# A change to a kernel

A Trainium2 kernel in Tile. Each change is traced through the code before it is run; then its result is given, and at the end why.

## The inputs

From the reference program:

~~~python
D_MODEL = 1024
BATCH = 1
SEQ = 4096
DEPTH = 1
CHUNK = 64
MEM_LEN = 256
D_MIX = D_MODEL
HEAD_DIM = 64
SSM_WIDTH = D_MIX // 2
SSM_HEADS = SSM_WIDTH // HEAD_DIM
SSM_GROUPS = 2
SSM_STATE = 128
CONV_WIDTH = 4
CONV_DIM = SSM_WIDTH + 2 * SSM_GROUPS * SSM_STATE
SSM_IN = CONV_DIM + SSM_WIDTH + SSM_HEADS
RWKV_WIDTH = D_MIX // 4
RWKV_HEADS = RWKV_WIDTH // HEAD_DIM
DECAY_LORA = 64
AAA_LORA = 64
RWKV_IN = 4 * RWKV_WIDTH + DECAY_LORA + AAA_LORA
XATTN_WIDTH = D_MIX - SSM_WIDTH - RWKV_WIDTH
XATTN_HEADS = XATTN_WIDTH // HEAD_DIM
XATTN_IN = 2 * XATTN_WIDTH
IN_WIDTH = SSM_IN + RWKV_IN + XATTN_IN
NORM_EPS = 1e-6
LNX_EPS = 64e-5
L2_EPS = 1e-12
kernel_name = "hymba_ssd_rwkv7_memxattn_trunk"
_first_inputs = setup_inputs
_narrow_inputs = setup_inputs
~~~

The reference program's inputs, by name, type and shape:

~~~text
x: float32 [1, 4096, 1024]
mem: float32 [1, 256, 1024]
mem_norm_w: float32 [1024]
w_mem_kv: float32 [1024, 512]
pre_norm_w: float32 [1, 1024]
w_in: float32 [1, 1024, 3208]
conv_w: float32 [1, 4, 1024]
conv_b: float32 [1, 1024]
dt_bias: float32 [1, 8]
a_log: float32 [1, 8]
d_skip: float32 [1, 8]
ssm_norm_w: float32 [1, 512]
shift_mu: float32 [1, 1152]
w0: float32 [1, 256]
w2: float32 [1, 64, 256]
a0: float32 [1, 256]
a2: float32 [1, 64, 256]
k_k: float32 [1, 256]
k_a: float32 [1, 256]
r_k: float32 [1, 4, 64]
lnx_w: float32 [1, 256]
lnx_b: float32 [1, 256]
w_out: float32 [1, 1024, 1024]
post_norm_w: float32 [1, 1024]
~~~

## The kernel

This version passes the check below. Parts that the changes do not touch are left out, as marked.

~~~python
from contextlib import ExitStack
import concourse.bass as bass
import concourse.tile as tile
from concourse import mybir
from concourse._compat import with_exitstack
F32 = mybir.dt.float32
F32R = mybir.dt.float32r
BF16 = mybir.dt.bfloat16
AF = mybir.ActivationFunctionType
ALU = mybir.AluOpType
AX = mybir.AxisListType
P = 128
D = 1024
KB = D // P
NT = 256
NPT = NT // P
C_DT = 1536
C_RW = 1544
C_XQ = C_RW + 1152
C_XG = C_XQ + 256
EXPM05 = 0.6065306597126334
@with_exitstack
# ... lines 23 to 28 left out
):
    nc = tc.nc
    phases = dbg["phases"] if dbg else "ABC"
    S = x.shape[1]
    NS = S // NT
    x2, out2, w2d, wo2d = x[0], out[0], w_in[0], w_out[0]
    v, s, g, te, sy = nc.vector, nc.scalar, nc.gpsimd, nc.tensor, nc.sync
    const = ctx.enter_context(tc.tile_pool(name="const", bufs=1))
    hp = ctx.enter_context(tc.tile_pool(name="hp", bufs=2))
    ps = ctx.enter_context(tc.tile_pool(name="ps", bufs=1, space=bass.MemoryType.PSUM))
    wc_pool = ctx.enter_context(tc.tile_pool(name="wc", bufs=2, side="right"))
    dram = ctx.enter_context(tc.tile_pool(name="dram", bufs=1, space=bass.MemoryType.DRAM))
    def psum(tag, bufs):
        return ps.tile([P, 512], F32, name="ps_" + tag, tag=tag, bufs=bufs)
    ps_tr = lambda: psum("tr", 2)
    ps_pj = lambda: psum("pj", 2)
    ones = const.tile([P, P], F32, name="ones")
    v.memset(ones, 1.0)
    ident = const.tile([P, P], F32, name="ident")
    g.affine_select(out=ident, in_=ones, pattern=[[1, P]], compare_op=ALU.is_equal,
                    fill=0.0, base=0, channel_multiplier=-1)
    mhalf = const.tile([P, 32], F32, name="mhalf")
# ... lines 51 to 53 left out
    def load_w(src, c0, w, scale, stp, bufs=2):
        hi, lo = w
        n = hi.shape[2]
        for kq in range(4):
            st = stp[:, kq * 2:kq * 2 + 2, :] if hasattr(stp, "bitcast") else stp.tile([P, 2, 256], F32, name="w_st", tag="wst", bufs=bufs)
            sy.dma_start(out=st[:, :, 0:n], in_=src[kq * 2 * P:(kq + 1) * 2 * P, c0:c0 + n].rearrange("(k p) c -> p k c", p=P))
            if scale is not None:
                for k in range(2):
                    ki = kq * 2 + k
                    sc = scale[:, ki:ki + 1]
                    s.activation(out=hi[:, ki, :], in_=st[:, k, 0:n], func=AF.Copy, scale=sc)
                    v.scalar_tensor_tensor(out=lo[:, ki, :], in0=st[:, k, 0:n], scalar=sc, in1=hi[:, ki, :].bitcast(F32),
                                           op0=ALU.mult, op1=ALU.subtract)
            else:
                ks = slice(kq * 2, kq * 2 + 2)
                s.copy(out=hi[:, ks, :], in_=st[:, :, 0:n])
                v.tensor_tensor(out=lo[:, ks, :], in0=st[:, :, 0:n], in1=hi[:, ks, :].bitcast(F32), op=ALU.subtract)
            yield
    def wtile(pool, n, tag):
        return (pool.tile([P, KB, n], F32R, name="w_hi", tag=tag + "h"),
                pool.tile([P, KB, n], F32R, name="w_lo", tag=tag + "l"))
    def blocks(w):
        return [(w[0][:, :, b_ * P:(b_ + 1) * P], w[1][:, :, b_ * P:(b_ + 1) * P]) for b_ in range(w[0].shape[2] // P)]
    def weave(*streams, until=None):
        live = [[e[0], e[1], 0, e[2] if len(e) > 2 else 0] for e in streams]
        while live and (until is None or any(e[0] is until for e in live)):
            cur = min(live, key=lambda e: (e[2] + 0.5) / e[1])
            try:
                with tc.high_priority(offset=cur[3]) if cur[3] else ExitStack():
                    next(cur[0])
                cur[2] += 1
            except StopIteration:
                live.remove(cur)
        return [e[0] for e in live]
    def new_hT():
        return (hp.tile([P, KB, NT], F32R, name="hh", tag="hh"), hp.tile([P, KB, NT], F32R, name="hl", tag="hl"))
    def load_hT(i, hT):
        for n_ in range(2):
            sy.dma_start(out=hT[n_].bitcast(F32), in_=hTd[i][:, n_])
        yield
    def row_rstd(src, junk, rs, n_):
        s.activation(out=junk, in_=src, func=AF.Square, accum_out=rs)
        g.tensor_scalar(out=rs, in0=rs, scalar1=1.0 / n_, scalar2=1e-6, op0=ALU.mult, op1=ALU.add)
        g.tensor_tensor(out=rs, in0=rs, in1=mhalf[:, 0:1], op=ALU.pow)
    def split_T(src, hT, t):
        for half in range(2):
            pt = ps_tr()
            for q in range(4):
                k = half * 4 + q
                te.transpose(pt[:, q * P:(q + 1) * P], src[:, k * P:(k + 1) * P], ident)
            ks, tsl = slice(half * 4, half * 4 + 4), slice(t * P, (t + 1) * P)
            ptv = pt.rearrange("p (k c) -> p k c", c=P)
            s.copy(out=hT[0][:, ks, tsl], in_=ptv)
            v.tensor_tensor(out=hT[1][:, ks, tsl], in0=ptv, in1=hT[0][:, ks, tsl].bitcast(F32), op=ALU.subtract)
            yield
    def proj_cm(w, hT, outp, step=24):
        n = 0
        for k in range(KB):
            for (a, b) in ((w[0], hT[0]), (w[0], hT[1]), (w[1], hT[0])):
                te.matmul(outp, lhsT=a[:, k, :], rhs=b[:, k, :], start=(n == 0), stop=(n == 3 * KB - 1))
                n += 1
                if n % step == 0:
                    yield
    def proj_tm(w, hT, t, ncol, outp, step=24):
        tsl = slice(t * P, (t + 1) * P)
        n = 0
        for k in range(KB):
            for (a, b) in ((hT[0], w[0]), (hT[0], w[1]), (hT[1], w[0])):
                te.matmul(outp, lhsT=a[:, k, tsl], rhs=b[:, k, 0:ncol], start=(n == 0), stop=(n == 3 * KB - 1))
                n += 1
                if n % step == 0:
                    yield
    def chain(*gens):
        for gen in gens:
            yield from gen
    def drain(gen):
        for _ in gen:
            pass
    hTd = [dram.tile([P, 2, KB, NT], F32, name=f"hTd{i}") for i in range(NS)]
    ysT = [dram.tile([P, 4, NT], F32, name=f"ysT{i}") for i in range(NS)]
    yrT = [dram.tile([P, 2, NT], F32, name=f"yrT{i}") for i in range(NS)]
    def phase_a():
        a_l, a_r = ExitStack(), ExitStack()
        as1 = a_r.enter_context(tc.tile_pool(name="as1", bufs=1, side="right"))
        wA_pool = a_r.enter_context(tc.tile_pool(name="wA", bufs=2, side="right"))
        ac = a_l.enter_context(tc.tile_pool(name="ac", bufs=1, reuse_waits="tile"))
        prw = ac.tile([P, D], F32, name="prw")
        triu = ac.tile([P, P], F32, name="triu")
        g.affine_select(out=triu, in_=ones, pattern=[[1, P]], compare_op=ALU.is_ge,
                        fill=0.0, base=0, channel_multiplier=-1)
        H = 8
        def build_hT(i, hT, store=True):
            for t in range(NPT):
                j = i * NPT + t
                xt = as1.tile([P, D], F32, name="xt", tag="xt", bufs=2)
# ... lines 149 to 151 left out
                junk = as1.tile([P, D], BF16, name="junk", tag="junk")
                rs = as1.tile([P, 1], F32, name="rs", tag="rs", bufs=2)
# ... lines 154 to 162 left out
        def store_hT(i, hT):
            for n_ in range(2):
                sy.dma_start(out=hTd[i][:, n_], in_=hT[n_].bitcast(F32))
# ... lines 166 to 170 left out
        bc8 = ac.tile([P, 3, 8], F32, name="bc8")
        negA = ac.tile([P, 8], F32, name="negA")
        nw = ac.tile([P, 512], F32, name="nw")
        dtw = as1.tile([P, KB, 8], F32, name="dtw", tag="th")
        hx = new_hT()
        with tc.tile_pool(name="wst0", bufs=1, reuse_waits="tile") as wst0:
# ... lines 177 to 190 left out
        prow = as1.tile([P, 2, NT + 3], F32, name="prow", tag="ux0")[:, 0, 0:P]
# ... lines 192 to 203 left out
        prm["all"] = const.tile([P, r0], F32, name="pcol")
        cwh = const.tile([P, 40], F32, name="cwh")
        def params():
            pps = ps_tr()
            te.transpose(pps[:, 0:r0], prow[0:r0, :], ident[0:r0, 0:r0])
            s.copy(out=prm["all"], in_=pps[:, 0:r0])
            v.tensor_scalar(out=cwh[:, 0:32], in0=col("cw"), scalar1=0.5, scalar2=None, op0=ALU.mult)
            v.tensor_scalar(out=cwh[:, 32:40], in0=col("cb"), scalar1=0.5, scalar2=None, op0=ALU.mult)
            s.activation(out=negA, in_=bc8[:, 1, :], func=AF.Exp)
            v.tensor_scalar(out=negA, in0=negA, scalar1=-1.0, scalar2=None, op0=ALU.mult)
            v.tensor_scalar(out=nw, in0=nw, scalar1=0.5, scalar2=None, op0=ALU.mult)
        aw = a_l.enter_context(tc.tile_pool(name="aw", bufs=1, reuse_waits="tile"))
        halo = ac.tile([P, 8, 3], F32, name="halo")
        v.memset(halo, 0.0)
        st0 = aw.tile([P, 512], F32, name="prev", tag="prev", bufs=2)
        g.memset(st0, 0.0)
        state = {"prev": st0}
        def stage1(i, hT, r):
            r["zs"] = []
            dtr = as1.tile([P, NPT, 8], F32, name="dtr", tag="dtr", bufs=2)
            for t in range(NPT):
                zst = ac.tile([P, 512], F32, name="zs", tag="zs", bufs=3)
                for gz in range(2):
                    pz = ps_pj()
                    yield from proj_tm(wz[gz], hT, t, 260, pz[:, 0:260])
                    tz = as1.tile([P, 256], F32, name="tz", tag="tz", bufs=2)
# ... lines 230 to 239 left out
            for gq in (2, 3, 0, 1):
# ... lines 241 to 245 left out
                ux = as1.tile([P, 2, NT + 3], F32, name=f"ux{gq}", tag=f"ux{gq}")
# ... lines 247 to 250 left out
                cc = aw.tile([P, 2, NT], F32, name=f"cc{gq}", tag=f"cc{gq}", bufs=1 if gq < 2 else 2)
# ... lines 252 to 259 left out
                th = as1.tile([P, 2, NT], F32, name="th", tag="th")
# ... lines 261 to 266 left out
        def dt_path(i, dtr, r):
            T16 = lambda nm, b=1, p_=as1: p_.tile([P, NPT, 8], F32, name=nm, tag=nm, bufs=b)
# ... lines 269 to 296 left out
            acT = as1.tile([16, P], F32, name="acT", tag="acT", bufs=2)
            s.copy(out=acT, in_=pat[0:16, 0:P])
            rowd = dram.tile([16, P], F32, name=f"rowd{i}")
            sy.dma_start(out=rowd, in_=acT)
            Rs = []
            for c in range(NPT):
                R = aw.tile([P, 8, P], F32, name="R", tag="R", bufs=2)
# ... lines 304 to 309 left out
        def stage2(i, r):
            q = [{} for _ in range(NPT)]
            def decay(c):
                R, acs = r["R"][c], r["acs"][:, c, :]
                last = R[:, :, P - 1:P].rearrange("p h o -> p (h o)")
                cd = aw.tile([P, 8], F32, name="cd", tag="cd", bufs=2)
                s.activation(out=cd, in_=last, func=AF.Exp)
                de = aw.tile([P, 8], F32, name="de", tag="de", bufs=2)
# ... lines 318 to 324 left out
            def tmaj(c):
# ... lines 326 to 333 left out
                xst = aw.tile([P, 512], F32, name="xst", tag="xst", bufs=2)
                s.copy(out=xst, in_=px)
                btm = aw.tile([P, 256], F32, name="btm", tag="btm")
                s.copy(out=btm, in_=pb[:, 0:256])
                xdt = aw.tile([P, 512], F32, name="xdt", tag="xdt")
                v.tensor_tensor(out=h3(xdt), in0=h3(xst), in1=b3(r["dt"][:, c, :]), op=ALU.mult)
                xde = aw.tile([P, 512], F32, name="xde", tag="xde")
# ... lines 341 to 343 left out
            def gram(c):
                cs = slice(c * P, (c + 1) * P)
                bt, ct, R = r["xbc"][0], r["xbc"][1], r["R"][c]
                pg = psum("g", 1)
                for gr in range(2):
                    te.matmul(pg[:, gr * P:(gr + 1) * P], lhsT=bt[:, gr, cs], rhs=ct[:, gr, cs], start=True, stop=True)
                for gr in range(2):
                    v.tensor_tensor(out=R[:, gr * 4:gr * 4 + 4, :], in0=R[:, gr * 4:gr * 4 + 4, :],
                                    in1=pg[:, gr * P:(gr + 1) * P].unsqueeze(1).broadcast_to([P, 4, P]), op=ALU.mult)
            def yoff(c):
# ... lines 354 to 359 left out
                nprev = aw.tile([P, 512], F32, name="prev", tag="prev", bufs=2)
                g.tensor_tensor(out=h3(nprev), in0=h3(prev), in1=b3(q[c]["cd"]), op=ALU.mult)
                y = aw.tile([P, 512], F32, name="y", tag="y")
# ... lines 363 to 366 left out
            def states(c):
                pst, nprev = psum("st", 1), state["prev"]
                for gr in range(2):
                    te.matmul(pst[:, gr * 256:gr * 256 + 256], lhsT=q[c]["btm"][:, gr * P:(gr + 1) * P],
                              rhs=q[c]["xde"][:, gr * 256:gr * 256 + 256], start=True, stop=True)
                v.tensor_tensor(out=nprev, in0=nprev, in1=pst, op=ALU.add)
            def ydiag(c):
# ... lines 374 to 380 left out
                sq = aw.tile([P, 2], F32, name="sq", tag="sq", bufs=2)
# ... lines 382 to 390 left out
            def yout(c):
                y = q[c]["y"]
                py = ps_tr()
                for b_ in range(4):
                    te.transpose(py[:, b_ * P:(b_ + 1) * P], y[:, b_ * P:(b_ + 1) * P], ident)
                yT = aw.tile([P, 4, P], F32, name="yT", tag="yT")
                s.copy(out=yT.rearrange("p b t -> p (b t)"), in_=py)
                sy.dma_start(out=ysT[i][:, :, c * P:(c + 1) * P], in_=yT)
# ... lines 399 to 422 left out
        hT = hT0
# ... lines 424 to 437 left out
    def phase_b(a_tail, a_l):
        b_l, b_r = ExitStack(), ExitStack()
        right = lambda nm, n_: b_r.enter_context(tc.tile_pool(name=nm, bufs=n_, side="right", reuse_waits="tile"))
# ... lines 441 to 444 left out
        wsb = ws_s.enter_context(tc.tile_pool(name="wsb", bufs=2, side="right", reuse_waits="tile"))
        C = 64
        NC_ = NT // C
        NPC = 2 * NC_
        wr, wk = (wtile(wc_pool, 256, "wc") for _ in range(2))
        wlat, wv, wg = wtile(wcB, P, "wl"), wtile(wcB, 256, "wv"), wtile(wcB, 256, "wg")
        def load_b():
            for c_, w_ in ((1024, wlat), (256, wk), (0, wr), (512, wv), (768, wg)):
                yield from load_w(w2d, C_RW + c_, w_, None, wsb)
        hT0 = new_hT()
        drain(load_hT(0, hT0))
        wl = bs.tile([P, 256], F32, name="wl", tag="tt", bufs=2)
        sy.dma_start(out=wl[0:64, :], in_=w2[0])
        sy.dma_start(out=wl[64:128, :], in_=a2[0])
        wlh, wll = bs.tile([P, 256], F32R, name="wlh"), bs.tile([P, 256], F32R, name="wll")
        s.copy(out=wlh, in_=wl)
        v.tensor_tensor(out=wll, in0=wl, in1=wlh.bitcast(F32), op=ALU.subtract)
        hsel = bs.tile([P, 2], F32, name="hsel")
        for h in range(2):
            v.tensor_reduce(out=hsel[:, h:h + 1], in_=ident[:, h * 64:h * 64 + 64], axis=AX.X, op=ALU.add)
        hones = bs.tile([P, P], F32, name="hones")
# ... lines 466 to 468 left out
        smask = bs.tile([P, NC_, C + 1], F32, name="smask")
        v.memset(smask, 1.0)
        v.memset(smask[:, :, 0:1], 0.0)
        lw = bs.tile([P, 2, NC_, C + 1], F32, name="lw")
        v.memset(lw, 0.0)
        mu = col("mu")
        omu = bs.tile([P, 9], F32, name="omu")
        v.tensor_scalar(out=omu, in0=mu, scalar1=-1.0, scalar2=1.0, op0=ALU.mult, op1=ALU.add)
        cm = bs.tile([P, 9], F32, name="cm")
        v.memset(cm, 0.0)
        def scaled(nm, src, m_, a_, pool=bs):
            t_ = pool.tile([P, 2], F32, name=nm)
            v.tensor_scalar(out=t_, in0=col(src), scalar1=m_, scalar2=a_, op0=ALU.mult, op1=ALU.add)
            return t_
        w0h, a0h = scaled("w0h", "w0", 0.5, 0.0), scaled("a0h", "a0", 0.5, 0.0)
        kah, kai = scaled("kah", "ka", 0.5, 0.0), scaled("kai", "ka", -0.5, 1.0)
        B2 = lambda nm, b=1, p_=bs: p_.tile([P, 2, NT], F32, name=nm, tag=nm, bufs=b)
        ch = lambda t_: t_.rearrange("p b (c t) -> p b c t", t=C)
        def shifted(hT, ws, m0, nm, mid=None, pool=None, at=0):
# ... lines 488 to 495 left out
            us = (pool or bs).tile([P, nb, NT], F32, name=nm, tag=nm, bufs=2 if nm == "tt" else 1)
            tt = bs.tile([P, 2, NT], F32, name="tt", tag="tt", bufs=2)
# ... lines 498 to 504 left out
        def stage1(i, hT, res):
# ... lines 506 to 508 left out
            lath = bs.tile([P, NT], F32R, name="lath", tag="lath")
            latl = bs.tile([P, NT], F32R, name="latl", tag="latl")
# ... lines 511 to 513 left out
            E1 = o_.tile([P, 2, NC_, C + 1], F32, name="E1", tag="E1")
            rho = bs.tile([P, 16], F32, name="rho", tag="rho")
            AR = o_.tile([P, 2, NC_, 2, C], F32, name="AR", tag="AR")
            BK = o_.tile([P, 2, NC_, 2, C], F32, name="BK", tag="BK")
            e_in, e_ex, e_ng = E1[:, :, :, 1:], E1[:, :, :, 0:C], lw[:, :, :, 1:]
            def lora():
                pls = (ps_tr(), ps_pj())
                for b_ in range(2):
                    for n_, (a, b) in enumerate(((wlh, lath), (wlh, latl), (wll, lath))):
                        for h, pl in enumerate(pls):
                            hs = slice(h * 64, h * 64 + 64)
                            te.matmul(pl[:, b_ * NT:(b_ + 1) * NT], lhsT=a[hs, b_ * P:(b_ + 1) * P], rhs=b[hs, :],
                                      start=(n_ == 0), stop=(n_ == 2))
                for pl, th, bias in ((pls[0], thw, w0h), (pls[1], tha, a0h)):
                    for b_ in range(2):
                        s.activation(out=th[:, b_, :], in_=pl[:, b_ * NT:(b_ + 1) * NT], func=AF.Tanh, scale=0.5,
                                     bias=bias[:, b_:b_ + 1])
# ... lines 531 to 540 left out
            m = bs.tile([P, 2, NT], F32, name="m", tag="tt", bufs=2)
# ... lines 542 to 547 left out
            def norm():
                pss = ps_tr()
                for b_ in range(2):
                    te.matmul(pss[:, b_ * NT:(b_ + 1) * NT], lhsT=hones, rhs=sq[:, b_, :], start=True, stop=True)
                v.transpose(out=rhx.rearrange("p a b -> p (a b)"), in_=pss)
                g.tensor_scalar(out=rho, in0=rhx[:, :, 0], scalar1=2.0, scalar2=1e-24, op0=ALU.mult, op1=ALU.max)
                g.tensor_tensor(out=rho, in0=rho, in1=mhalf[:, 0:16], op=ALU.pow)
# ... lines 555 to 566 left out
            def unit():
                v.transpose(out=rhx, in_=rho.unsqueeze(2).broadcast_to([P, 16, 32]))
                v.tensor_tensor(out=kkn, in0=kkn, in1=rhx.rearrange("p (b a) c -> p b (a c)", b=2), op=ALU.mult)
                rk = B2("sq")
                rks.append(rk)
                for b_ in range(2):
                    v.scalar_tensor_tensor(out=rk[:, b_, :], in0=r[:, b_, :], scalar=col("rk")[:, b_:b_ + 1], in1=k[:, b_, :],
# ... lines 574 to 582 left out
            def bonus():
                pb = ps_tr()
                for b_ in range(2):
                    te.matmul(pb[:, b_ * NT:(b_ + 1) * NT], lhsT=hones, rhs=rks[0][:, b_, :], start=True, stop=True)
                v.tensor_tensor(out=bv, in0=vv, in1=pb.rearrange("p (b t) -> p b t", b=2), op=ALU.mult)
            gg = yield from shifted(hT, wg, 6, "ug", mid=bonus, pool=o_)
            tg = bs.tile([P, 2, NT], F32, name="tt", tag="tt", bufs=2)
            s.activation(out=tg, in_=gg, func=AF.Tanh, scale=0.5)
            v.scalar_tensor_tensor(out=gg, in0=tg, scalar=1.0, in1=gg, op0=ALU.add, op1=ALU.mult)
            res.update(v=vv, bv=bv, sg=gg)
        r0_ = {}
        weave((a_tail, 10), (chain(load_b(), stage1(0, hT0, r0_)), 48))
        ws_s.close()
        a_l.close()
        left = lambda nm: b_l.enter_context(tc.tile_pool(name=nm, bufs=1, reuse_waits="tile"))
        bo.append(left("bo1"))
        bw = left("bw")
        lm = bw.tile([P, 2], F32, name="lm")
        idv = ident.rearrange("p (a b) -> p a b", b=2)
        for n_ in range(2):
            v.tensor_reduce(out=lm[:, n_:n_ + 1], in_=idv[:, :, n_], axis=AX.X, op=ALU.add)
        hm = bw.tile([P, 1], F32, name="hm")
        v.tensor_reduce(out=hm, in_=ident.rearrange("p (a b) -> p a b", b=64)[:, :, 0:32], axis=AX.XY, op=ALU.add)
        amask = bw.tile([P, P], F32, name="amask")
        mk = bw.tile([P, 256], F32, name="mk", tag="t512", bufs=2)
# ... lines 608 to 614 left out
        nct = bw.tile([P, 16, 32], F32, name="nct")
        v.memset(nct, 0.0)
        pw = bw.tile([P, NPC, 32], F32, name="pw")
        v.memset(pw, 0.0)
        lwh, lbh = scaled("lwh", "lw", 0.5, 0.0, bw), scaled("lbh", "lb", 0.5, 0.0, bw)
        st0 = bw.tile([P, 2, C], F32, name="ST", tag="ST", bufs=4)
        v.memset(st0, 0.0)
        state = {"ST": st0}
        def stage2(i, r):
            AR, BK, E1 = r["AR"], r["BK"], r["E1"]
            AT = bw.tile([P, NPC, 2, P], F32, name="AT", tag="AT", bufs=2)
            for p_ in range(2):
                pas = (psum("g", 1), ps_tr()) if i == NS - 1 else (psum("yd", 1), psum("st", 1))
                for c_ in range(NC_):
                    for h, pa in enumerate(pas):
# ... lines 630 to 638 left out
            for q in range(4):
                qs = slice(q * 32, q * 32 + 32)
                h, half = q // 2, q % 2
                (s.copy if half else v.tensor_copy)(
                    out=nct[qs, :, 0:2 * NPC].rearrange("p t (c b) -> p c b t", b=2),
                    in_=AT[qs, :, h, half * 32:half * 32 + 32].rearrange("p c (b t) -> p c b t", b=2))
            yield
            nl = bw.tile([P, 16, 32], F32, name="t512", tag="t512", bufs=2)
            v.transpose(out=nl.rearrange("p a b -> p (a b)"), in_=nct.rearrange("p a b -> p (a b)"))
            N = bw.tile([P, 16, 16], F32, name="N", tag="N")
            T = bw.tile([P, 16, 16], F32, name="T", tag="T")
# ... lines 650 to 662 left out
            te_ = bw.tile([P, 16, 32], F32, name="t512", tag="t512", bufs=2)
            for tb in range(2):
                v.tensor_scalar(out=te_[:, :, tb * 16:tb * 16 + 16], in0=T, scalar1=lm[:, tb:tb + 1], scalar2=None, op0=ALU.mult)
            dt_ = bw.tile([P, 16, 32], F32, name="t512", tag="t512", bufs=2)
            v.transpose(out=dt_.rearrange("p a b -> p (a b)"), in_=te_.rearrange("p a b -> p (a b)"))
            TT = bw.tile([P, NPC, 2, 32], F32, name="TT", tag="TT", bufs=2)
            Df = bw.tile([P, NPC, 32], F32, name="Df", tag="Df", bufs=2)
            Dt = bw.tile([P, NPC, 32], F32, name="Dt", tag="Dt")
# ... lines 671 to 673 left out
            for pc in range(NPC):
                for q in range(4):
                    qs = slice(q * 32, q * 32 + 32)
                    h, half = q // 2, q % 2
                    te.matmul(pp[qs, pc * 16:pc * 16 + 16], lhsT=AT[qs, pc, h, half * 32:half * 32 + 32], rhs=Df[qs, pc, 0:16],
                              start=True, stop=True)
            yield
            s.copy(out=pw[:, :, 0:16], in_=pp[:, 0:NPC * 16].rearrange("p (c t) -> p c t", t=16))
            po = psum("g", 1)
            for pc in range(NPC):
                for q in range(4):
                    qs = slice(q * 32, q * 32 + 32)
                    te.matmul(po[qs, pc * 16:pc * 16 + 16], lhsT=pw[qs, pc, :], rhs=Dt[qs, pc, 16:32], start=True, stop=True)
            yield
            v.tensor_tensor(out=Dt[:, :, 16:32], in0=Dt[:, :, 16:32], in1=po[:, 0:NPC * 16].rearrange("p (c t) -> p c t", t=16),
                            op=ALU.add)
            Df = bw.tile([P, NPC, 32], F32, name="Df", tag="Df", bufs=2)
# ... lines 691 to 698 left out
            p2 = bw.tile([P, NPC, 32], F32, name="p2", tag="Df", bufs=2)
# ... lines 700 to 711 left out
            for h in range(2):
                a_ = slice(h * 64, h * 64 + 32)
                (s.copy if h else v.tensor_copy)(out=TT[a_, :, 1, :], in_=po[a_, 0:NPC * 32].rearrange("p (c t) -> p c t", t=32))
            r.update(AT=AT, TT=TT)
        def join(i, r):
            while "TT" not in r:
                yield
            AR, BK, E1, AT = r["AR"], r["BK"], r["E1"], r["AT"]
            UV = bw.tile([P, NPC, 2, C], F32, name="UV", tag="UV")
            pv = ps_tr()
            for p_ in range(2):
                for c2 in range(NC_ // 2):
                    o = (p_ * 2 + c2) * P
                    te.transpose(pv[:, o:o + P], r["v"][:, p_, c2 * P:(c2 + 1) * P], ident)
            for h in range(2):
                os_ = slice((1 - h) * 64, (1 - h) * 64 + 64)
                for par in range(2):
                    (s.copy if par == h else v.tensor_copy)(
                        out=UV[os_, par::2, h, :],
                        in_=pv[par * 64:par * 64 + 64].rearrange("p (x c) -> p x c", c=P)[:, :, h * 64:h * 64 + 64])
            yield
            BKt = bw.tile([P, NPC, P], F32, name="BKt", tag="BKt")
            for p_ in range(2):
                pt = ps_tr()
                for c_ in range(NC_):
                    te.transpose(pt[:, c_ * P:(c_ + 1) * P], BK[:, p_, c_].rearrange("p a t -> p (a t)"), ident)
                s.copy(out=BKt[:, p_ * NC_:(p_ + 1) * NC_, :].rearrange("p c j -> p (c j)"), in_=pt)
                yield
            for h in range(2):
                hs = slice(h * 64, h * 64 + 64)
                v.tensor_copy(out=AT[hs, :, h, 0:C].rearrange("p (b c) t -> p b c t", b=2), in_=AR[hs, :, :, 0, :])
            rr = bw.tile([P, 2, NC_, C], F32, name="rr", tag="rr")
            s.copy(out=rr, in_=AR[:, :, :, 1, :])
            el = bw.tile([P, 2, NC_], F32, name="el", tag="el")
            g.tensor_copy(out=el, in_=E1[:, :, :, C])
            r.update(UV=UV, BKt=BKt, rr=rr, el=el)
        def stage3(i, r):
            rr, el, AT, UV, BKt, TT = (r[n_] for n_ in ("rr", "el", "AT", "UV", "BKt", "TT"))
            pys = [psum("yd", 1), psum("st", 1)]
            sts = []
            for c_ in range(NC_):
                ST = state["ST"]
                pcs = (c_, NC_ + c_)
                yield
                for h in range(2):
                    hs = slice(h * 64, h * 64 + 64)
                    (s.copy if h else v.tensor_copy)(out=UV[hs, c_::NC_, h, :], in_=ST[hs])
                S0 = bw.tile([P, 2, C], F32, name="S0", tag="S0")
                g.tensor_tensor(out=S0, in0=ST, in1=el[:, :, c_:c_ + 1].broadcast_to([P, 2, C]), op=ALU.mult)
                pch = psum("yo", 1)
                for p_, pc in enumerate(pcs):
                    for h in range(2):
                        hs = slice(h * 64, h * 64 + 64)
                        te.matmul(pch[hs, p_ * C:p_ * C + C], lhsT=AT[:, pc, h, 0:C], rhs=UV[:, pc, h, :], start=True, stop=True)
                yield
                X = bw.tile([P, 2, C], F32, name="X", tag="X")
                v.tensor_copy(out=X, in_=pch[:, 0:128].rearrange("p (b t) -> p b t", b=2))
                for p_, pc in enumerate(pcs):
                    for h in range(2):
                        hs = slice(h * 64, h * 64 + 64)
                        te.matmul(pch[hs, 128 + p_ * C:128 + p_ * C + C], lhsT=TT[hs, pc].rearrange("p a t -> p (a t)"),
                                  rhs=X[hs, p_, :], start=True, stop=True)
                yield
                for h in range(2):
                    hs = slice(h * 64, h * 64 + 64)
                    (s.copy if h else v.tensor_copy)(out=UV[hs, c_::NC_, h, :],
                                                     in_=pch[hs, 128:256].rearrange("p (b t) -> p b t", b=2))
                for p_, pc in enumerate(pcs):
                    for h in range(2):
                        hs = slice(h * 64, h * 64 + 64)
                        te.matmul(pch[hs, 256 + p_ * C:256 + p_ * C + C], lhsT=BKt[:, pc, hs], rhs=UV[:, pc, h, :],
                                  start=True, stop=True)
                STn = bw.tile([P, 2, C], F32, name="ST", tag="ST", bufs=4)
                v.tensor_tensor(out=STn, in0=S0, in1=pch[:, 256:384].rearrange("p (b t) -> p b t", b=2), op=ALU.add)
                state["ST"] = STn
                sts.append(ST)
                if c_ % 2 == 1:
                    for p_ in range(2):
                        for h in range(2):
                            hs = slice(h * 64, h * 64 + 64)
                            for step in range(2):
                                for par in range(2):
                                    cq = c_ - 1 + par
                                    pc = p_ * NC_ + cq
                                    o = ((c_ // 2) * 2 + p_) * C
                                    yo = pys[h][par * 64:par * 64 + 64, o:o + C]
                                    if step == 0:
                                        te.matmul(yo, lhsT=rr[hs, p_, cq, :], rhs=sts[cq][hs, p_, :], start=True, stop=False)
                                    else:
                                        te.matmul(yo, lhsT=AT[:, pc, h, C:2 * C], rhs=UV[:, pc, h, :], start=False, stop=True)
            r["py"] = pys
        def stage4(i, r):
            pys = r["py"]
            mean = bw.tile([P, 2, 4], F32, name="mean", tag="mean")
            for h in range(2):
                v.tensor_reduce(out=mean[:, h, :], in_=pys[h][:, 0:256].rearrange("p (c t) -> p c t", t=C), axis=AX.X, op=ALU.add)
            g.tensor_scalar(out=mean, in0=mean, scalar1=1.0 / C, scalar2=None, op0=ALU.mult)
            yc = bw.tile([P, NPC, C], F32, name="yc", tag="yc")
            for h in range(2):
                v.tensor_tensor(out=yc[:, h::2, :], in0=pys[h][:, 0:256].rearrange("p (c t) -> p c t", t=C),
                                in1=mean[:, h, :].unsqueeze(2).broadcast_to([P, 4, C]), op=ALU.subtract)
            yq = bw.tile([P, NPC, C], F32, name="yq", tag="t512", bufs=2)
            s.activation(out=yq, in_=yc, func=AF.Square)
            var = bw.tile([P, NPC], F32, name="var", tag="var")
            v.tensor_reduce(out=var, in_=yq, axis=AX.X, op=ALU.add)
            g.tensor_scalar(out=var, in0=var, scalar1=1.0 / C, scalar2=64e-5, op0=ALU.mult, op1=ALU.add)
            g.tensor_tensor(out=var, in0=var, in1=mhalf[:, 0:NPC], op=ALU.pow)
            v.tensor_tensor(out=yc, in0=yc, in1=var.unsqueeze(2).broadcast_to([P, NPC, C]), op=ALU.mult)
            yield
            yield
            yield
            pt = ps_tr()
            for p_ in range(2):
                for c2 in range(NC_ // 2):
                    te.transpose(pt[:, p_ * NT + c2 * P:p_ * NT + (c2 + 1) * P],
                                 yc[:, c2 * 4 + p_ * 2:c2 * 4 + p_ * 2 + 2, :].rearrange("p h t -> p (h t)"), ident)
            yT = B2("t512", 2, bw)
            for b_ in range(2):
                s.activation(out=yT[:, b_, :], in_=pt[:, b_ * NT:(b_ + 1) * NT], func=AF.Identity, scale=lwh[:, b_:b_ + 1],
                             bias=lbh[:, b_:b_ + 1])
            g.tensor_tensor(out=yT, in0=yT, in1=r["bv"], op=ALU.add)
            v.tensor_tensor(out=yT, in0=yT, in1=r["sg"], op=ALU.mult)
            sy.dma_start(out=yrT[i], in_=yT)
            r["out"] = True
        wqg = []
        def load_qg(r):
            st = new_hT()
            for n_, c_ in enumerate((C_XQ, C_XG)):
                for kq in range(2):
                    sy.dma_start(out=st[n_][:, kq * 4:kq * 4 + 4, :].bitcast(F32),
                                 in_=w2d[kq * 512:kq * 512 + 512, c_:c_ + 256].rearrange("(k p) c -> p k c", p=P))
            while "r" not in r:
                yield
            for n_ in range(2):
                w_ = wtile(wc_pool, 256, "wc")
                wqg.append(w_)
                for kq in range(4):
                    ks = slice(kq * 2, kq * 2 + 2)
                    src = st[n_][:, ks, :].bitcast(F32)
                    s.copy(out=w_[0][:, ks, :], in_=src)
                    v.tensor_tensor(out=w_[1][:, ks, :], in0=src, in1=w_[0][:, ks, :].bitcast(F32), op=ALU.subtract)
                    yield
        rs_ = [r0_]
        hT = new_hT()
        drain(load_hT(1, hT))
        def when(r, key):
            while key not in r:
                yield
        last = NS - 1
        for i in range(1, NS):
            rs_.append({})
            first = stage1(i, hT, rs_[i])
            if i < last:
                back = [stage3(i - 2, rs_[i - 2]), stage4(i - 2, rs_[i - 2])] if i >= 2 else []
                hT = new_hT()
                weave((stage2(i - 1, rs_[i - 1]), 16), (chain(*back, join(i - 1, rs_[i - 1])), 18), (first, 28),
                      (load_hT(i + 1, hT), 4))
                continue
            r0, r1, r2 = rs_[i - 2:]
            solve = chain(stage2(i - 1, r1), when(r0, "out"), when(r2, "BK"), stage2(i, r2))
            back = chain(stage3(i - 2, r0), stage4(i - 2, r0), join(i - 1, r1), stage3(i - 1, r1), stage4(i - 1, r1),
                         when(r2, "sg"), join(i, r2), stage3(i, r2), stage4(i, r2))
            left_ = weave((solve, 24), (back, 24), (first, 28), (load_qg(r2), 20), until=first)
        keep = dram.tile([P, 2, 2, NT], F32, name="keep")
        for n_, nm in enumerate(("bv", "sg")):
            sy.dma_start(out=keep[:, n_], in_=r1[nm])
        b_r.close()
        def tail(hold):
            if "out" not in r1:
                for n_, nm in enumerate(("bv", "sg")):
                    r1[nm] = hold[:, n_ * 2:n_ * 2 + 2, :].bitcast(F32)
                    sy.dma_start(out=r1[nm], in_=keep[:, n_])
            return [(gen, 20 if gen is solve else 24) for gen in left_]
        return tail, b_l, wqg, r1
    def phase_c(b_tail, b_l, wqg, r14):
        right = lambda nm: tc.tile_pool(name=nm, bufs=1, side="right", reuse_waits="tile")
        ca = ctx.enter_context(right("ca"))
        H = 4
        kh = [ca.tile([P, 2, NT], F32R, name=f"kh{h}") for h in range(2)]
        kl = ca.tile([P, 2, NT], F32R, name="kl")
        vm = ca.tile([P, 2, 256], F32, name="vm")
        wq, wxg = wqg
        def memory(cm):
            wk_ = wtile(cm, 256, "wkv")
            mT = new_hT()
            for t in range(2):
                mt = cm.tile([P, D], F32, name="mt", tag="mt")
                sy.dma_start(out=mt, in_=mem[0][t * P:(t + 1) * P, :])
                mj = cm.tile([P, D], BF16, name="mj", tag="mj")
                ms = cm.tile([P, 1], F32, name="ms", tag="ms")
# ... lines 902 to 904 left out
                yield from split_T(mt, mT, t)
            yield from load_w(w_mem_kv, 0, wk_, col("memw"), cm)
            pk = ps_pj()
            for b_, w_ in enumerate(blocks(wk_)):
# ... lines 909 to 915 left out
            wv_ = wtile(cm, 256, "wkv")
            yield from load_w(w_mem_kv, 256, wv_, col("memw"), cm)
            for t in range(2):
                pv = ps_pj()
                yield from proj_tm(wv_, mT, t, 256, pv[:, 0:256], 8)
                s.activation(out=vm[:, t, :], in_=pv[:, 0:256], func=AF.Copy, scale=0.5)
        def attn(i, hT, Y):
            r = {}
            if i == 1:
                r = ahead
            else:
                yield from qg(hT, r, 24)
            rest(i, Y)
            yield from units(Y, r)
        def qg(hT, r, step):
            qs = [ca.tile([P, 2, NT], F32R, name=f"qs{h}", tag=f"qs{h}", bufs=2) for h in range(2)]
            pq = ps_pj()
            for b_ in range(2):
                yield from proj_cm(blocks(wq)[b_], hT, pq[:, b_ * NT:(b_ + 1) * NT], step)
            pqv = pq.rearrange("p (b t) -> p b t", b=2)
            for h in range(2):
                hs, os_ = slice(h * 64, h * 64 + 64), slice((1 - h) * 64, (1 - h) * 64 + 64)
                s.copy(out=qs[h][hs], in_=pqv[hs])
                v.tensor_tensor(out=qs[h][os_], in0=pqv[hs], in1=qs[h][hs].bitcast(F32), op=ALU.subtract)
            pg = ps_pj()
            for b_ in range(2):
                yield from proj_cm(blocks(wxg)[b_], hT, pg[:, b_ * NT:(b_ + 1) * NT], step)
            pgv = pg.rearrange("p (b t) -> p b t", b=2)
            sg = ca.tile([P, 2, NT], F32, name="sg", tag="sg", bufs=2)
            s.activation(out=sg, in_=pgv, func=AF.Tanh, scale=0.5)
            v.scalar_tensor_tensor(out=sg, in0=sg, scalar=1.0, in1=pgv, op0=ALU.add, op1=ALU.mult)
            r.update(qs=qs, sg=sg)
        def rest(i, Y):
            YH, YL = Y
            for n_ in range(3):
                yl = ca.tile([P, 2, NT], F32, name="yl", tag="yl")
                sy.dma_start(out=yl, in_=ysT[i][:, n_ * 2:n_ * 2 + 2, :] if n_ < 2 else yrT[i])
                bs = slice(n_ * 2, n_ * 2 + 2)
                s.copy(out=YH[:, bs, :], in_=yl)
                v.tensor_tensor(out=YL[:, bs, :], in0=yl, in1=YH[:, bs, :].bitcast(F32), op=ALU.subtract)
        def units(Y, r, tags=("g", "yo")):
            YH, YL = Y
            qs, sg = r["qs"], r["sg"]
            un = [(t, g_) for t in range(NPT) for g_ in range(2)]
            prs, pos = {}, {}
            def score(t, g_):
                ts_ = slice(t * P, (t + 1) * P)
                pr = ca.tile([P, 2, 256], F32, name="pr", tag="pr", bufs=2)
                mx = ca.tile([P, 2], F32, name="mx", tag="mx", bufs=2)
                sm = ca.tile([P, 2], F32, name="sm", tag="sm", bufs=2)
                psc = psum(tags[g_], 1) if tags else ps_pj()
                hs = slice(g_ * 64, g_ * 64 + 64)
                for p_ in range(2):
                    o = psc[:, p_ * 256:p_ * 256 + 256]
                    te.matmul(o, lhsT=qs[g_][:, p_, ts_], rhs=kh[g_][:, p_, :], start=True, stop=False)
                    te.matmul(o, lhsT=qs[g_][hs, p_, ts_], rhs=kl[hs, p_, :], start=False, stop=True)
                v.tensor_reduce(out=mx, in_=psc.rearrange("p (h m) -> p h m", h=2), axis=AX.X, op=ALU.max)
                g.tensor_scalar(out=mx, in0=mx, scalar1=-1.0, scalar2=None, op0=ALU.mult)
# ... lines 974 to 980 left out
            def turn(t, g_):
                pr = prs[t, g_]
                pT = ca.tile([P, 2, 2, P], F32, name="pT", tag="pT")
                pt = ps_tr()
                for h in range(2):
                    for m_ in range(2):
                        o = (h * 2 + m_) * P
                        te.transpose(pt[:, o:o + P], pr[:, h, m_ * P:(m_ + 1) * P], ident)
                s.copy(out=pT.rearrange("p h m t -> p (h m t)"), in_=pt)
                prs[t, g_] = pT
            def value(t, g_):
# ... lines 992 to 1000 left out
                if g_ == 1:
                    ya = sg[:, :, ts_]
                    v.tensor_tensor(out=ya, in0=po[:, 0:256].rearrange("p (b t) -> p b t", b=2), in1=ya, op=ALU.mult)
                    s.copy(out=YH[:, 6:8, ts_], in_=ya)
# ... lines 1005 to 1016 left out
        def outp(i, Y):
            for t in range(NPT):
                j = i * NPT + t
                xr = cw.tile([P, D], F32, name="xr", tag="xr", bufs=2)
                sy.dma_start(out=xr, in_=x2[j * P:(j + 1) * P, :])
                pos = [psum("yd", 1), psum("st", 1)]
                for n_ in range(4):
                    yield from proj_tm(wo[n_], Y, t, 256, pos[n_ // 2][:, (n_ % 2) * 256:(n_ % 2) * 256 + 256], 12)
                sq = cw.tile([P, 2], F32, name="sq", tag="sq2", bufs=2)
                ots = []
                for n_ in range(2):
                    ot = cw.tile([P, 512], F32, name="ot", tag="ot", bufs=2)
                    s.activation(out=ot, in_=pos[n_], func=AF.Square, accum_out=sq[:, n_:n_ + 1])
                    ots.append(ot)
                g.tensor_tensor(out=sq[:, 0:1], in0=sq[:, 0:1], in1=sq[:, 1:2], op=ALU.add)
                g.tensor_scalar(out=sq[:, 0:1], in0=sq[:, 0:1], scalar1=1.0 / D, scalar2=1e-6, op0=ALU.mult, op1=ALU.add)
                g.tensor_tensor(out=sq[:, 0:1], in0=sq[:, 0:1], in1=mhalf[:, 0:1], op=ALU.pow)
                for n_ in range(2):
                    cs = slice(n_ * 512, n_ * 512 + 512)
                    v.scalar_tensor_tensor(out=ots[n_], in0=pos[n_], scalar=sq[:, 0:1], in1=pnw[:, cs], op0=ALU.mult, op1=ALU.mult)
                    g.tensor_tensor(out=xr[:, cs], in0=ots[n_], in1=xr[:, cs], op=ALU.add)
                sy.dma_start(out=out2[j * P:(j + 1) * P, :], in_=xr)
        new_Y = lambda p: (p.tile([P, KB, NT], F32R, name="yh"), p.tile([P, KB, NT], F32R, name="ylo"))
        Ys = [new_Y(ca)]
        wo = []
        def load_o(pool, st, n_):
            wo.append((pool.tile([P, KB, 256], F32R, name=f"wo{n_}h"), pool.tile([P, KB, 256], F32R, name=f"wo{n_}l")))
            yield from load_w(wo2d, 256 * n_, wo[n_], None, st, 1)
        tail = b_tail(Ys[0][0])
        late = ExitStack()
        ahead = {}
        def start():
            hT = new_hT()
            yield from load_hT(0, hT)
            r = {}
            with right("cm") as cm:
                yield from chain2(memory(cm), qg(hT, r, 8))
            wr = ctx.enter_context(right("wr"))
            ws = late.enter_context(right("ws"))
            for n_ in range(2):
                yield from load_o(wr, ws, n_)
            hT1 = new_hT()
            yield from load_hT(1, hT1)
            both = [units(Ys[0], r, None), qg(hT1, ahead, 8)]
            while both:
                for gen in list(both):
                    try:
                        next(gen)
                    except StopIteration:
                        both.remove(gen)
                    yield
            while "out" not in r14:
                yield
            rest(0, Ys[0])
        def chain2(x, y):
            for _ in range(8):
                next(x)
                yield
            yield from y
            yield from x
        weave(*tail, (start(), 52))
        b_l.close()
        late.close()
        cw = ctx.enter_context(tc.tile_pool(name="cw", bufs=1, reuse_waits="tile"))
        pnw = cw.tile([P, D], F32, name="pnw")
        sy.dma_start(out=pnw, in_=post_norm_w[0].partition_broadcast(P))
        Ys.append(new_Y(cw))
        def load_o2():
            for n_ in range(2, 4):
                w_ = (cw.tile([P, KB, 256], F32R, name=f"wo{n_}h"), cw.tile([P, KB, 256], F32R, name=f"wo{n_}l"))
                wo.append(w_)
                for half in range(2):
                    ks = slice(half * 4, half * 4 + 4)
                    st = cw.tile([P, D], F32, name="xr", tag="xr", bufs=2).rearrange("p (k c) -> p k c", c=256)
                    sy.dma_start(out=st, in_=wo2d[half * 4 * P:(half + 1) * 4 * P, 256 * n_:256 * n_ + 256].rearrange("(k p) c -> p k c", p=P))
                    s.copy(out=w_[0][:, ks, :], in_=st)
                    v.tensor_tensor(out=w_[1][:, ks, :], in0=st, in1=w_[0][:, ks, :].bitcast(F32), op=ALU.subtract)
                    yield
        for i in range(1, NS + 1):
            streams = [(outp(i - 1, Ys[(i - 1) % 2]), 16)]
            if i == 1:
                streams.append((load_o2(), 60))
            if i < NS:
                streams.append((attn(i, None if i == 1 else hT, Ys[i % 2]), 16))
            if i + 1 < NS:
                hT = new_hT()
                streams.append((load_hT(i + 1, hT), 4))
            weave(*streams)
    a_tail, a_l = phase_a()
    phase_c(*phase_b(a_tail, a_l))
    if dbg and ("ysT" in dbg or "yrT" in dbg):
        with tc.tile_pool(name="dbg", bufs=2) as dp:
            for i in range(NS):
                for src, dst in ((ysT, dbg.get("ysT")), (yrT, dbg.get("yrT"))):
                    if dst is None: continue
                    nb_ = src[i].shape[1]; t_ = dp.tile([P, nb_, NT], F32, name="dbgt")
                    sy.dma_start(out=t_, in_=src[i])
                    sy.dma_start(out=dst[:, :, i * NT:(i + 1) * NT].rearrange("b p t -> p b t"), in_=t_)
_INS = ["x", "mem", "mem_norm_w", "w_mem_kv", "pre_norm_w", "w_in", "conv_w", "conv_b", "dt_bias", "a_log",
        "d_skip", "ssm_norm_w", "shift_mu", "w0", "w2", "a0", "a2", "k_k", "k_a", "r_k", "lnx_w", "lnx_b",
        "w_out", "post_norm_w"]
_OUTS = [((1, 4096, 1024), "float32")]
def kernel(**inputs):
# ... lines 1120 to 1126 left out
    for name in _INS:
        a = _np.ascontiguousarray(inputs[name])
        arrays[f"in_{name}_dram"] = a
        args.append(nc.dram_tensor(f"in_{name}_dram", a.shape, _mybir.dt.from_np(a.dtype), kind="ExternalInput").ap())
    for i, (shape, dtype) in enumerate(_OUTS):
        dt = _mybir.dt.from_np(_np.dtype(dtype))
        args.append(nc.dram_tensor(f"out_{i}_dram", shape, dt, kind="ExternalOutput").ap())
# ... lines 1134 to 1138 left out
~~~

## The check

Each version is built for the chip and then run in the instruction-level simulator with its race detector on. The run must end, and the outputs must be finite and agree with the reference within bounds. A version can fail by a data race, a semaphore race, a deadlock, NaN or inf, wrong values, a read of memory that it has not written, or a refusal by the build. The simulator fills memory that was never written with NaN and refuses most reads of bytes that still belong to an earlier tile. Tile gives a tile its slot at its first write; tiles of one tag take their slots in the order in which the code first writes them, while other ready work may be reordered; a deadlock over slots is found when the kernel is built. The race detector takes semaphore waits and drains, with what follows from them, as order. Queue order serves between TensorE's matmuls and transposes, except in the row-tile case below; on another engine it does not order a compute instruction's write after an earlier compute instruction's read, whatever the distance. It also counts as data races, when nothing orders them, two engines on one PSUM bank and 32-partition quadrant, reads included; two matmuls from different row tiles of one tiling mode into one bank and quadrant; and two Pool instructions in which different Q7 cores both read or both write the same 16 partitions, the cores being counted from each operand's start partition. A wait on an engine's compute instruction covers its earlier compute instructions. Most reads of SBUF or PSUM bytes last written under another tensor's name are refused, padding included.

## Change 1, to the kernel above

~~~diff
--- before.py
+++ after.py
@@ -871,7 +871,7 @@
             solve = chain(stage2(i - 1, r1), when(r0, "out"), when(r2, "BK"), stage2(i, r2))
             back = chain(stage3(i - 2, r0), stage4(i - 2, r0), join(i - 1, r1), stage3(i - 1, r1), stage4(i - 1, r1),
                          when(r2, "sg"), join(i, r2), stage3(i, r2), stage4(i, r2))
-            left_ = weave((solve, 24), (back, 24), (first, 28), (load_qg(r2), 20), until=first)
+            left_ = weave((solve, 32), (back, 30), (first, 28), (load_qg(r2), 20), until=first)
         keep = dram.tile([P, 2, 2, NT], F32, name="keep")
         for n_, nm in enumerate(("bv", "sg")):
             sy.dma_start(out=keep[:, n_], in_=r1[nm])
@@ -921,14 +921,11 @@
                 s.activation(out=vm[:, t, :], in_=pv[:, 0:256], func=AF.Copy, scale=0.5)
         def attn(i, hT, Y):
             r = {}
-            if i == 1:
-                r = ahead
-            else:
-                yield from qg(hT, r, 24)
+            yield from qg(hT, r, 24)
             rest(i, Y)
             yield from units(Y, r)
         def qg(hT, r, step):
-            qs = [ca.tile([P, 2, NT], F32R, name=f"qs{h}", tag=f"qs{h}", bufs=2) for h in range(2)]
+            qs = [ca.tile([P, 2, NT], F32R, name=f"qs{h}", tag=f"qs{h}", bufs=1) for h in range(2)]
             pq = ps_pj()
             for b_ in range(2):
                 yield from proj_cm(blocks(wq)[b_], hT, pq[:, b_ * NT:(b_ + 1) * NT], step)
@@ -941,7 +938,7 @@
             for b_ in range(2):
                 yield from proj_cm(blocks(wxg)[b_], hT, pg[:, b_ * NT:(b_ + 1) * NT], step)
             pgv = pg.rearrange("p (b t) -> p b t", b=2)
-            sg = ca.tile([P, 2, NT], F32, name="sg", tag="sg", bufs=2)
+            sg = ca.tile([P, 2, NT], F32, name="sg", tag="sg", bufs=1)
             s.activation(out=sg, in_=pgv, func=AF.Tanh, scale=0.5)
             v.scalar_tensor_tensor(out=sg, in0=sg, scalar=1.0, in1=pgv, op0=ALU.add, op1=ALU.mult)
             r.update(qs=qs, sg=sg)
@@ -1017,7 +1014,7 @@
         def outp(i, Y):
             for t in range(NPT):
                 j = i * NPT + t
-                xr = cw.tile([P, D], F32, name="xr", tag="xr", bufs=2)
+                xr = cw.tile([P, D], F32, name="xr", tag="xr", bufs=3)
                 sy.dma_start(out=xr, in_=x2[j * P:(j + 1) * P, :])
                 pos = [psum("yd", 1), psum("st", 1)]
                 for n_ in range(4):
@@ -1041,10 +1038,9 @@
         wo = []
         def load_o(pool, st, n_):
             wo.append((pool.tile([P, KB, 256], F32R, name=f"wo{n_}h"), pool.tile([P, KB, 256], F32R, name=f"wo{n_}l")))
-            yield from load_w(wo2d, 256 * n_, wo[n_], None, st, 1)
+            yield from load_w(wo2d, 256 * n_, wo[n_], None, st, 2)
         tail = b_tail(Ys[0][0])
         late = ExitStack()
-        ahead = {}
         def start():
             hT = new_hT()
             yield from load_hT(0, hT)
@@ -1055,16 +1051,7 @@
             ws = late.enter_context(right("ws"))
             for n_ in range(2):
                 yield from load_o(wr, ws, n_)
-            hT1 = new_hT()
-            yield from load_hT(1, hT1)
-            both = [units(Ys[0], r, None), qg(hT1, ahead, 8)]
-            while both:
-                for gen in list(both):
-                    try:
-                        next(gen)
-                    except StopIteration:
-                        both.remove(gen)
-                    yield
+            yield from units(Ys[0], r, None)
             while "out" not in r14:
                 yield
             rest(0, Ys[0])
@@ -1087,17 +1074,19 @@
                 wo.append(w_)
                 for half in range(2):
                     ks = slice(half * 4, half * 4 + 4)
-                    st = cw.tile([P, D], F32, name="xr", tag="xr", bufs=2).rearrange("p (k c) -> p k c", c=256)
+                    st = cw.tile([P, D], F32, name="xr", tag="xr", bufs=3).rearrange("p (k c) -> p k c", c=256)
                     sy.dma_start(out=st, in_=wo2d[half * 4 * P:(half + 1) * 4 * P, 256 * n_:256 * n_ + 256].rearrange("(k p) c -> p k c", p=P))
                     s.copy(out=w_[0][:, ks, :], in_=st)
                     v.tensor_tensor(out=w_[1][:, ks, :], in0=st, in1=w_[0][:, ks, :].bitcast(F32), op=ALU.subtract)
                     yield
+        hT = new_hT()
+        drain(load_hT(1, hT))
         for i in range(1, NS + 1):
             streams = [(outp(i - 1, Ys[(i - 1) % 2]), 16)]
             if i == 1:
                 streams.append((load_o2(), 60))
             if i < NS:
-                streams.append((attn(i, None if i == 1 else hT, Ys[i % 2]), 16))
+                streams.append((attn(i, hT, Ys[i % 2]), 16))
             if i + 1 < NS:
                 hT = new_hT()
                 streams.append((load_hT(i + 1, hT), 4))
~~~

### Trace

Step 1, the hunks in order.
- `weave` for the last block: weights of `solve` 24 to 32 and `back` 24 to 30. This alters trace order, and with it the order of first writes in tag `tr`.
- `attn`: every block runs `qg`; the `ahead` branch goes.
- `qs0`, `qs1`, `sg` in `ca`: two slots to one.
- `xr` in `cw`: two slots to three, in `outp` and in `load_o2`.
- `load_o`: `wst` in `ws`, one slot to two.
- `start`: the block 1 load, and `qg` interleaved with `units`, go; plain `units` stays.
- Before the final loop: `hT = new_hT()` and a drained load of block 1, passed to `attn(1)`.

Step 2, space. Each of `qs0`, `qs1`, `sg` is 2*256*4 = 2048 bytes per partition, so `ca` falls by 6144. `wst` is 2*256*4 = 2048, so `ws` rises by 2048 while `ca` has already shrunk. `xr` is 1024*4 = 4096, so `cw` rises by 4096 against the same 6144. Both live sets are net smaller, by 4096 and 2048 bytes. Tag `xr` is asked for with `bufs=3` in both places. No refusal for space arises here.

Step 3, one slot for `qs` and `sg`. Does any second tile get written while the first still has readers to come in the code? Block 0: `qg(hT, r, 8)` writes them inside `chain2`, and `yield from units(Ys[0], r, None)` runs to its end before `start` ends. Then `attn(1)` in the weave of i = 1 runs `qg`, `rest`, `units` in sequence. `attn(2)` begins only in the next `weave`, which returns after all its streams end. Middle trip i = 8: `units` of 7 is fully traced before `qg` of 8. Last, i = 15: the same. So every new first write follows, in the code, all accessors of the old tile; Tile makes it wait for the release. No instruction of the old tile depends on the new one, so no cycle forms.

Step 4, are all bytes of `qs` written? `s.copy(out=qs[h][hs]...)` fills 64 partitions and the subtraction fills `os_`, the other 64. `sg` is filled by the Tanh. Nothing unwritten is read by the printed lines of `score`, and `ya = sg[:, :, ts_]` edits `sg` in place before the next tile. Lines of `score` and `value` are left out in part, but they are unchanged.

Step 5, `hT` for block 1. Who writes it before `qg` reads it? `drain(load_hT(1, hT))` traces both DMAs, covering `hh` and `hl`, out of `hTd[1]`, a block that phase B also loads with `load_hT(1, hT)`. Slots in `hp` are two per tag. Earlier tiles, block 0's `hT` and `mT`, have all readers inside `start`, which is finished. At i = 1, `streams.append((attn(i, hT, Ys[i % 2]), 16))` binds the block 1 pair when the generator is created, before `hT = new_hT()` rebinds the name for block 2. At i = 2 block 3 takes block 1's slot, whose readers are all traced. At i = 15 no load is appended, and at i = 16 no `attn`. Indices agree.

Step 6, removed names. `ahead` occurred in `attn`, in its assignment and in `start`; all three are gone. `hT1` and `both` were local.

Step 7, PSUM in the final loop. `attn(1)` now uses `pj` from `qg` as the other trips do; `outp` holds `yd` and `st`; `units` uses `g` and `yo` in `score`, `tr` in `turn` and `pj` in `value`; `load_o2` uses none. `pq` is evacuated before `pg` is allocated, so two `pj` slots suffice. In `start`, `units` with `tags` None takes `ps_pj`, now with no `qg` beside it, so pressure is lower.

Step 8, `xr` with three slots at i = 1. `outp(0)` holds one from its load to its store at the end of t = 0. `load_o2` writes four in turn, each released by the copy and subtraction in the same step. So two slots rotate. Is `wo[2]` present when `outp` reaches it? Each `proj_tm` has 24 matmuls and yields twice, so `wo[2]` is wanted in the fifth step, key 4.5/16 = 0.28. `load_o2` has keys 0.5/60 to 4.5/60 = 0.075 for all its steps, so it is already exhausted. That holds.

Step 9, weave weights. `weave` picks the smallest `(steps + 0.5) / weight`; the relative order of two streams depends only on those two. `load_qg` against `first` stays at 20 against 28, so `wq, wxg = wqg` finds what it found before. `solve` and `back` now run faster than `first`, and stay nearly in step with each other: 0.5/32 then 0.5/30, the old tie also choosing `solve`.

Step 10, does that pair meet over `yd`/`st`? `stage2(14)` takes `psum("yd", 1), psum("st", 1)`; `stage3(13)` first writes `pys` after six yields, in its seventh step. Keys there: `solve` 6.5/32 = 0.203 precedes `back` 6.5/30 = 0.217, as the tie did. The order is the old one through those steps. `stage2(15)` uses `g` and `tr`, so `stage3(14)` does not contend on `yd`/`st`.

Step 11, can faster progress read something early? `solve` is gated by `when(r0, "out")` and `when(r2, "BK")`; `back` by `while "TT" not in r` and `when(r2, "sg")`. These gates poll dictionary keys, whatever the rate. Where `stage1` sets `BK` is in left-out lines; `stage2` also takes `AR` and `E1` at that moment, and this cannot be seen.

Step 12, `AT`, `TT` have two slots: `stage2(15)` reuses block 13's, and `r0["out"]` comes after `stage3(13)`. `UV` and `BKt` have one, and `chain` keeps `join(14)` after `stage3(13)`. For `t512`, `yq` and `yT` are consumed inside the step that writes them, so neither is held over a yield.

Step 13, closing `b_r`. Yields of `back`: 12 + 3 + 3 + 12 + 3 = 33 to `out` of block 14. The faster rate only brings it nearer to the close. If `out` is set, `tail` skips the reload; `keep` is written and unread. If not, `r1[nm]` is repointed to `hold`, and `stage4` reads `r["bv"]` only when it gets there, after the three yields. `rest(0, Ys[0])` writes those bytes after `"out" in r14`. Both branches are sound.

Step 14, weighing. No certain fault was found. The riskiest new access is `qg` of a block rewriting the single `qs`/`sg` slot after the previous block's `units`; it is closed by `weave(*streams)` ending each trip, and by `units` being last in `attn` and ahead of `rest(0, Ys[0])` in `start`. The remaining doubt is the changed trace order near the hidden lines of `stage1` and `stage2`, where a slot cycle could exist. The forecast is a pass.

Verdict before the run: it passes the check (chance of passing: 87 in 100).

### Result

The version passed the check.

## Why change 1 passed

A near version deadlocked:

~~~text
DeadlockException: Deadlock detected!
Tile qs1_22081 (needed by I-22230, InstTensorCopy from kernel.py::938) is waiting for a slot of tag 'qs1' (without tag= or offset=, a tile's tag is its name) of pool 'ca' (bufs=1); all of that tag's slots are held by qs1_21554.
Tile ps_pj_22274 (needed by I-22275, InstMatmult from kernel.py::970) is waiting for a slot of tag 'pj' of pool 'ps' (bufs=2); all of that tag's slots are held by ps_pj_22082, ps_pj_22232.
Tile sg_22317 (needed by I-22318, InstActivation from kernel.py::945) is waiting for a slot of tag 'sg' (without tag= or offset=, a tile's tag is its name) of pool 'ca' (bufs=1); all of that tag's slots are held by sg_21755.
[cut]
~~~

From that version to this one:

~~~diff
--- before.py
+++ after.py
@@ -872,5 +872,5 @@
             back = chain(stage3(i - 2, r0), stage4(i - 2, r0), join(i - 1, r1), stage3(i - 1, r1), stage4(i - 1, r1),
                          when(r2, "sg"), join(i, r2), stage3(i, r2), stage4(i, r2))
-            left_ = weave((solve, 24), (back, 24), (first, 28), (load_qg(r2), 20), until=first)
+            left_ = weave((solve, 32), (back, 30), (first, 28), (load_qg(r2), 20), until=first)
         keep = dram.tile([P, 2, 2, NT], F32, name="keep")
         for n_, nm in enumerate(("bv", "sg")):
@@ -922,8 +922,5 @@
         def attn(i, hT, Y):
             r = {}
-            if i == 1:
-                r = ahead
-            else:
-                yield from qg(hT, r, 24)
+            yield from qg(hT, r, 24)
             rest(i, Y)
             yield from units(Y, r)
@@ -1045,5 +1042,4 @@
         tail = b_tail(Ys[0][0])
         late = ExitStack()
-        ahead = {}
         def start():
             hT = new_hT()
@@ -1056,14 +1052,5 @@
             for n_ in range(2):
                 yield from load_o(wr, ws, n_)
-            hT1 = new_hT()
-            yield from load_hT(1, hT1)
-            both = [units(Ys[0], r, None), qg(hT1, ahead, 8)]
-            while both:
-                for gen in list(both):
-                    try:
-                        next(gen)
-                    except StopIteration:
-                        both.remove(gen)
-                    yield
+            yield from units(Ys[0], r, None)
             while "out" not in r14:
                 yield
@@ -1093,4 +1080,6 @@
                     v.tensor_tensor(out=w_[1][:, ks, :], in0=st, in1=w_[0][:, ks, :].bitcast(F32), op=ALU.subtract)
                     yield
+        hT = new_hT()
+        drain(load_hT(1, hT))
         for i in range(1, NS + 1):
             streams = [(outp(i - 1, Ys[(i - 1) % 2]), 16)]
@@ -1098,5 +1087,5 @@
                 streams.append((load_o2(), 60))
             if i < NS:
-                streams.append((attn(i, None if i == 1 else hT, Ys[i % 2]), 16))
+                streams.append((attn(i, hT, Ys[i % 2]), 16))
             if i + 1 < NS:
                 hT = new_hT()
~~~

The riskiest edit is the cut of `qs0`, `qs1` and `sg` to `bufs=1`. It holds because `yield from units(Ys[0], r, None)` now ends before `start` does, and `attn(1)` calls `qg` only in a later `weave`. So the code writes every reader of the old tiles before the next first write, and each old tile is freed without needing the new one. Later blocks are serial too, since `weave(*streams)` drains each trip.

The near version kept one slot but ran `both = [units(Ys[0], r, None), qg(hT1, ahead, 8)]`. Its message shows the ring. `qs1_22081` (I-22230) waits for `qs1_21554`, block 0's tile, which later `score` matmuls still read. Matmul I-22275 waits for a `pj` slot. Both are held, likely by block 1's `pq` (`ps_pj_22082`, which I-22230 must empty) and `pg` (`ps_pj_22232`). `pg` in turn likely waits on the Tanh I-22318, blocked by `sg_21755`. The kernel before the change had the same interleaving, but `bufs=2` protected it.

The deciding rule comes from the message and the stated Tile behaviour: a tile takes a slot at its first write, and a tag's slots are given in code order. The Trainium skill does not decide it.

The trace in hindsight. The forecast was right. Step 3 decided it, with step 7's "now with no `qg` beside it" covering the `pj` half of the near version's ring.

One count is not shown to be exact, in step 13: "12 + 3 + 3 + 12 + 3 = 33". `join` also yields in `while "TT" not in r`, so 33 is a minimum. Nothing rests on it, as both branches of `tail` were closed separately.

The counts of steps 2, 8 and 10 recount correctly: net 4096 and 2048 bytes less, `wo[2]` wanted at 4.5/16, `pys` first written in the seventh step.

Steps 4, 10, 11 and 12 leaned in part on left-out lines of `score`, `value`, `stage1` and `stage2`. The pass settles the slot-cycle doubt for the new weights in the build and simulator; a chip was not run.

To carry over. When a change cuts a tag to one slot, check that the code finishes all readers of the old tile before the next tile's first write, and that no interleaved generator holds PSUM slots those readers still need.
